# Start-up reordering: split first x load, interleaved QA/KA pieces, PE warm-up, and the sample-cache copy moved into the FFN phase

A Trainium2 kernel in Tile, reviewed for correctness before it was run.

## The reference

~~~python
import functools
import jax, jax.numpy as jnp
from jax import lax
import numpy as np
D_MODEL = 2048
BATCH = 1
SEQ = 256
DEPTH = 1
DEC_BATCH = 1
DEC_SEQ = 64
PAST_LEN = 512
CHUNK = 64
N_PREV_CHUNKS = 8
BAND_ROWS = N_PREV_CHUNKS * CHUNK
D_MIX = D_MODEL
D_ATTN = D_MIX // 2
D_MLSTM = D_MIX - D_ATTN
HEAD_DIM_A = 64
N_HEADS_A = D_ATTN // HEAD_DIM_A
HEAD_DIM_B = 128
N_HEADS_B = D_MLSTM // HEAD_DIM_B
REL_CLIP = 256
CONV_W = 4
D_FF = -(-8 * D_MODEL // (3 * 256)) * 256
D_IN_PROJ = 3 * D_ATTN + 4 * D_MLSTM + 2 * N_HEADS_B
DN_ALPHA = (2.0 * DEPTH) ** 0.25
DN_BETA = (8.0 * DEPTH) ** -0.25
kernel_name = 'hybrid_chunkband_mlstm_stream_step'
def layer_norm(x, g, b, eps=1e-5):
    xf = x.astype(jnp.float32)
    mu = jnp.mean(xf, axis=-1, keepdims=True)
    var = jnp.mean(jnp.square(xf - mu), axis=-1, keepdims=True)
    return ((xf - mu) * lax.rsqrt(var + eps) * g + b).astype(x.dtype)
def head_rms_norm(h, g, eps=1e-6):
    hf = h.astype(jnp.float32)
    hf = hf * lax.rsqrt(jnp.mean(hf * hf, axis=-1, keepdims=True) + eps)
    return (hf * g.reshape(h.shape[-2], h.shape[-1])).astype(h.dtype)
def split_in_proj(z):
    sizes = [D_ATTN, D_ATTN, D_ATTN, 2 * D_MLSTM, D_MLSTM, D_MLSTM, N_HEADS_B, N_HEADS_B]
    return jnp.split(z, [int(s) for s in np.cumsum(sizes)[:-1]], axis=-1)
def attend(q, k, v, bias, valid):
    s = jnp.einsum('bqhd,bkhd->bhqk', q, k).astype(jnp.float32) * (HEAD_DIM_A ** -0.5)
    s = s + bias[None].astype(jnp.float32)
    if valid is not None:
        s = jnp.where(valid[None, None, None, :], s, -jnp.inf)
    p = jax.nn.softmax(s, axis=-1)
    return jnp.einsum('bhqk,bkhd->bqhd', p.astype(v.dtype), v)
def chunk_band_attention_prompt(q, k, v, rel_bias):
    B, S, H, Dh = q.shape
    n_chunks = S // CHUNK
    band = BAND_ROWS + CHUNK
    pad = jnp.zeros((B, BAND_ROWS, H, Dh), k.dtype)
    k_pad = jnp.concatenate([pad, k], axis=1)
    v_pad = jnp.concatenate([pad, v], axis=1)
    rel = jnp.arange(CHUNK)[:, None] + BAND_ROWS - jnp.arange(band)[None, :]
    bias = rel_bias[:, jnp.clip(rel, -REL_CLIP, REL_CLIP) + REL_CLIP]
    def one_chunk(c):
        start = c * CHUNK
        qc = lax.dynamic_slice_in_dim(q, start, CHUNK, axis=1)
        kc = lax.dynamic_slice_in_dim(k_pad, start, band, axis=1)
        vc = lax.dynamic_slice_in_dim(v_pad, start, band, axis=1)
        valid = (start - BAND_ROWS + jnp.arange(band)) >= 0
        return attend(qc, kc, vc, bias, valid)
    out = lax.map(one_chunk, jnp.arange(n_chunks))
    out = jnp.moveaxis(out, 0, 1).reshape(B, S, H, Dh)
    n_keep = min(BAND_ROWS, S)
    return out, k[:, S - n_keep:], v[:, S - n_keep:]
def chunk_band_attention_sample(q, k, v, cache_k, cache_v, rel_bias):
    B, L, H, Dh = q.shape
    n_past = cache_k.shape[1]
    k_all = jnp.concatenate([cache_k.astype(k.dtype), k], axis=1)
    v_all = jnp.concatenate([cache_v.astype(v.dtype), v], axis=1)
    key_off = jnp.concatenate([jnp.arange(n_past) - n_past, jnp.arange(L)])
    rel = jnp.arange(L)[:, None] - key_off[None, :]
    bias = rel_bias[:, jnp.clip(rel, -REL_CLIP, REL_CLIP) + REL_CLIP]
    out = attend(q, k_all, v_all, bias, None)
    n_keep = min(BAND_ROWS, n_past + L)
    return out, k_all[:, n_past + L - n_keep:], v_all[:, n_past + L - n_keep:]
def mlstm_chunk(state, inputs):
    C, n, m = state
    q, k, v, ig, lf = inputs
    L = q.shape[1]
    F = jnp.cumsum(lf, axis=1)
    a = F + m[:, None, :]
    causal = jnp.tril(jnp.ones((L, L), dtype=bool))
    d = jnp.where(causal[None, :, :, None],
                  F[:, :, None, :] - F[:, None, :, :] + ig[:, None, :, :], -jnp.inf)
    m_t = jnp.maximum(a, jnp.max(d, axis=2))
    w_inter = jnp.exp(a - m_t)
    s = jnp.einsum('bthd,bjhd->btjh', q, k) * jnp.exp(d - m_t[:, :, None, :])
    num = jnp.einsum('btjh,bjhe->bthe', s, v) + w_inter[..., None] * jnp.einsum('bthd,bhde->bthe', q, C)
    den = jnp.sum(s, axis=2) + w_inter * jnp.einsum('bthd,bhd->bth', q, n)
    h = num / jnp.maximum(jnp.abs(den), jnp.exp(-m_t))[..., None]
    F_L = F[:, -1]
    g = F_L[:, None, :] - F + ig
    a_L = F_L + m
    m_new = jnp.maximum(a_L, jnp.max(g, axis=1))
    w_old = jnp.exp(a_L - m_new)
    w_k = jnp.exp(g - m_new[:, None, :])
    C_new = w_old[..., None, None] * C + jnp.einsum('bjh,bjhd,bjhe->bhde', w_k, k, v)
    n_new = w_old[..., None] * n + jnp.einsum('bjh,bjhd->bhd', w_k, k)
    return (C_new, n_new, m_new), h
def mlstm_mixer(qk_raw, v, i_pre, f_pre, conv_buf, state, w_conv, b_conv, b_igate, b_fgate):
    B, L, _ = qk_raw.shape
    qk_pad = jnp.concatenate([conv_buf.astype(qk_raw.dtype), qk_raw], axis=1)
    qk = b_conv + sum(qk_pad[:, j:j + L] * w_conv[j] for j in range(CONV_W))
    qk = jax.nn.silu(qk).astype(jnp.float32)
    q = qk[..., :D_MLSTM].reshape(B, L, N_HEADS_B, HEAD_DIM_B)
    k = qk[..., D_MLSTM:].reshape(B, L, N_HEADS_B, HEAD_DIM_B) * (HEAD_DIM_B ** -0.5)
    vf = v.astype(jnp.float32).reshape(B, L, N_HEADS_B, HEAD_DIM_B)
    ig = (i_pre + b_igate).astype(jnp.float32)
    lf = jax.nn.log_sigmoid((f_pre + b_fgate).astype(jnp.float32))
    state = tuple(s.astype(jnp.float32) for s in state)
    if L > CHUNK:
        n_chunks = L // CHUNK
        to_chunks = lambda t: jnp.moveaxis(t.reshape(B, n_chunks, CHUNK, *t.shape[2:]), 1, 0)
        new_state, h = lax.scan(mlstm_chunk, state, tuple(to_chunks(t) for t in (q, k, vf, ig, lf)))
        h = jnp.moveaxis(h, 0, 1).reshape(B, L, N_HEADS_B, HEAD_DIM_B)
    else:
        new_state, h = mlstm_chunk(state, (q, k, vf, ig, lf))
    return h, new_state, qk_pad[:, L:]
def trunk_layer(x, attention, conv_buf, mlstm_state, w_in, b_igate, b_fgate, w_conv, b_conv,
                g_attn_norm, g_mlstm_norm, w_out, ln1_g, ln1_b, w_ffn_gate, w_ffn_up, w_ffn_down,
                ln2_g, ln2_b):
    B, L, _ = x.shape
    z = x @ w_in
    qa, ka, va, qk_raw, vb, ob, ib, fb = split_in_proj(z)
    to_heads = lambda t: t.reshape(B, L, N_HEADS_A, HEAD_DIM_A)
    attn, new_k, new_v = attention(to_heads(qa), to_heads(ka), to_heads(va))
    h_b, new_state, new_conv = mlstm_mixer(qk_raw, vb, ib, fb, conv_buf, mlstm_state,
                                           w_conv, b_conv, b_igate, b_fgate)
    attn_out = head_rms_norm(attn, g_attn_norm).reshape(B, L, D_ATTN)
    mlstm_out = (head_rms_norm(h_b, g_mlstm_norm).reshape(B, L, D_MLSTM)
                 * jax.nn.sigmoid(ob)).astype(x.dtype)
    mix = jnp.concatenate([attn_out, mlstm_out], axis=-1) @ w_out
    x1 = layer_norm(DN_ALPHA * x + mix, ln1_g, ln1_b)
    ffn = (jax.nn.silu(x1 @ w_ffn_gate) * (x1 @ w_ffn_up)) @ w_ffn_down
    y = layer_norm(DN_ALPHA * x1 + ffn, ln2_g, ln2_b)
    return y, new_k, new_v, new_conv, new_state
def setup_inputs(seed: int = 0) -> dict:
    key = jax.random.key(seed)
    ks = jax.random.split(key, 24)
    nrm = lambda k, shape, scale: scale * jax.random.normal(k, shape, jnp.float32)
    band = min(BAND_ROWS, PAST_LEN)
    return {
        'x_prompt': nrm(ks[0], (BATCH, SEQ, D_MODEL), 1.0),
        'x_sample': nrm(ks[1], (DEC_BATCH, DEC_SEQ, D_MODEL), 1.0),
        'cache_attn_k': nrm(ks[2], (DEPTH, DEC_BATCH, band, N_HEADS_A, HEAD_DIM_A), 1.0),
        'cache_attn_v': nrm(ks[3], (DEPTH, DEC_BATCH, band, N_HEADS_A, HEAD_DIM_A), 1.0),
        'state_conv': nrm(ks[4], (DEPTH, DEC_BATCH, CONV_W - 1, 2 * D_MLSTM), 1.0),
        'state_mlstm_C': nrm(ks[5], (DEPTH, DEC_BATCH, N_HEADS_B, HEAD_DIM_B, HEAD_DIM_B), 0.3),
        'state_mlstm_n': nrm(ks[6], (DEPTH, DEC_BATCH, N_HEADS_B, HEAD_DIM_B), 0.3),
        'state_mlstm_m': nrm(ks[7], (DEPTH, DEC_BATCH, N_HEADS_B), 1.0),
        'w_in': nrm(ks[8], (DEPTH, D_MODEL, D_IN_PROJ), D_MODEL ** -0.5),
        'b_igate': nrm(ks[9], (DEPTH, N_HEADS_B), 0.5),
        'b_fgate': 3.0 + nrm(ks[10], (DEPTH, N_HEADS_B), 0.5),
        'w_conv': nrm(ks[11], (DEPTH, CONV_W, 2 * D_MLSTM), CONV_W ** -0.5),
        'b_conv': nrm(ks[12], (DEPTH, 2 * D_MLSTM), 0.01),
        'rel_bias': nrm(ks[13], (DEPTH, N_HEADS_A, 2 * REL_CLIP + 1), 0.5),
        'g_attn_norm': 1.0 + nrm(ks[14], (DEPTH, D_ATTN), 0.01),
        'g_mlstm_norm': 1.0 + nrm(ks[15], (DEPTH, D_MLSTM), 0.01),
        'w_out': nrm(ks[16], (DEPTH, D_MIX, D_MODEL), DN_BETA * D_MIX ** -0.5),
        'ln1_g': 1.0 + nrm(ks[17], (DEPTH, D_MODEL), 0.01),
        'ln1_b': nrm(ks[18], (DEPTH, D_MODEL), 0.01),
        'w_ffn_gate': nrm(ks[19], (DEPTH, D_MODEL, D_FF), D_MODEL ** -0.5),
        'w_ffn_up': nrm(ks[20], (DEPTH, D_MODEL, D_FF), D_MODEL ** -0.5),
        'w_ffn_down': nrm(ks[21], (DEPTH, D_FF, D_MODEL), DN_BETA * D_FF ** -0.5),
        'ln2_g': 1.0 + nrm(ks[22], (DEPTH, D_MODEL), 0.01),
        'ln2_b': nrm(ks[23], (DEPTH, D_MODEL), 0.01),
    }
def reference(x_prompt, x_sample, cache_attn_k, cache_attn_v, state_conv, state_mlstm_C,
              state_mlstm_n, state_mlstm_m, w_in, b_igate, b_fgate, w_conv, b_conv, rel_bias,
              g_attn_norm, g_mlstm_norm, w_out, ln1_g, ln1_b, w_ffn_gate, w_ffn_up, w_ffn_down,
              ln2_g, ln2_b):
    xp, xs = x_prompt, x_sample
    bp = x_prompt.shape[0]
    new_p, new_s = [], []
    for l in range(DEPTH):
        weights = (w_in[l], b_igate[l], b_fgate[l], w_conv[l], b_conv[l], g_attn_norm[l],
                   g_mlstm_norm[l], w_out[l], ln1_g[l], ln1_b[l], w_ffn_gate[l], w_ffn_up[l],
                   w_ffn_down[l], ln2_g[l], ln2_b[l])
        zero_conv = jnp.zeros((bp, CONV_W - 1, 2 * D_MLSTM), xp.dtype)
        zero_state = (jnp.zeros((bp, N_HEADS_B, HEAD_DIM_B, HEAD_DIM_B), jnp.float32),
                      jnp.zeros((bp, N_HEADS_B, HEAD_DIM_B), jnp.float32),
                      jnp.zeros((bp, N_HEADS_B), jnp.float32))
        attn_p = functools.partial(chunk_band_attention_prompt, rel_bias=rel_bias[l])
        xp, kp, vp, cp, (Cp, n_p, mp) = trunk_layer(xp, attn_p, zero_conv, zero_state, *weights)
        new_p.append((kp, vp, cp, Cp, n_p, mp))
        attn_s = functools.partial(chunk_band_attention_sample, cache_k=cache_attn_k[l],
                                   cache_v=cache_attn_v[l], rel_bias=rel_bias[l])
        xs, ks_, vs, cs, (Cs, n_s, ms) = trunk_layer(
            xs, attn_s, state_conv[l], (state_mlstm_C[l], state_mlstm_n[l], state_mlstm_m[l]), *weights)
        new_s.append((ks_, vs, cs, Cs, n_s, ms))
    k_p, v_p, conv_p, C_p, n_p, m_p = [jnp.stack(t) for t in zip(*new_p)]
    k_s, v_s, conv_s, C_s, n_s, m_s = [jnp.stack(t) for t in zip(*new_s)]
    return (xp, xs, k_p, v_p, conv_p, C_p, n_p, m_p, k_s, v_s, conv_s, C_s, n_s, m_s)
_first_inputs = setup_inputs
def setup_inputs(seed=0):
    import zlib
    import numpy as np
    out = dict(_first_inputs(seed))
    spreads = {}
    factors = {'state_mlstm_n': 3.548,
     'b_conv': 3.002,
     'g_attn_norm': 8.0,
     'g_mlstm_norm': 8.0,
     'ln1_g': 5.414,
     'ln1_b': 5.459,
     'ln2_g': 5.662,
     'ln2_b': 5.757}
    for name, (base, spread) in spreads.items():
        noise = np.random.default_rng([zlib.crc32(name.encode()), seed]).standard_normal(out[name].shape)
        drawn = base * np.exp(spread * noise) if base else spread * noise
        out[name] = __import__('jax').numpy.asarray(drawn.astype(out[name].dtype))
    for name, factor in factors.items():
        out[name] = (out[name] * factor).astype(out[name].dtype)
    return out
_narrow_inputs = setup_inputs
def setup_inputs(seed=0):
    out = dict(_narrow_inputs(seed))
    wider = {'g_attn_norm': 5.67,
     'g_mlstm_norm': 10.44,
     'ln1_g': 4.68,
     'ln1_b': 4.74,
     'ln2_g': 6.34,
     'ln2_b': 6.37}
    for name, times in wider.items():
        mean = out[name].mean()
        out[name] = (mean + times * (out[name] - mean)).astype(out[name].dtype)
    return out
_drawn_inputs = setup_inputs
def setup_inputs(seed=0):
    import zlib
    import numpy as np
    out = dict(_drawn_inputs(seed))
    spreads = {}
    factors = {}
    for name, (base, spread) in spreads.items():
        noise = np.random.default_rng([zlib.crc32(name.encode()), seed]).standard_normal(out[name].shape)
        drawn = base * np.exp(spread * noise) if base else spread * noise
        out[name] = __import__('jax').numpy.asarray(drawn.astype(out[name].dtype))
    for name, factor in factors.items():
        out[name] = (out[name] * factor).astype(out[name].dtype)
    return out
~~~

## The kernel before

This version passed the check below.

Parts that the change does not touch are left out, as marked.

~~~python
import numpy as np
import concourse.bacc as _bacc
import concourse.bass as bass
import concourse.tile as tile
from concourse import mybir
from concourse.bass_utils import run_bass_kernel_spmd
from concourse.masks import make_identity
F32 = mybir.dt.float32
F32R = mybir.dt.float32r
I32 = mybir.dt.int32
AF = mybir.ActivationFunctionType
ALU = mybir.AluOpType
AX = mybir.AxisListType
PE = mybir.EngineType.PE
ACT = mybir.EngineType.Activation
DVE = mybir.EngineType.DVE
P = 128
DM = 2048
KT = DM // P
SP = 256
SS = 64
T = SP + SS
PAST = 512
BAND = PAST + SS
HA = 16
HB = 8
DFF = 5632
FT = DFF // P
ALPHA = 2.0 ** 0.25
LOOKAHEAD = 2
PIECE = 1024
TOK = [(0, 128), (128, 128), (256, 64)]
QA, KA, VA, QR, KR, VB, OB, IB = 0, 1024, 2048, 3072, 4096, 5120, 6144, 7168
CP0, CS0, CW = 3, 262, 326
CO = CW - 3
QS0 = 259
class Piece:
    def __init__(self, src, nk, ncol, rhs, first, last, done, group, perm):
        self.src, self.nk, self.ncol, self.rhs = src, nk, ncol, rhs
        self.first, self.last, self.done = first, last, done
        self.group, self.perm = group, perm
def build(tc, I, O):
    nc = tc.nc
# ... lines 44 to 47 left out
def _build(tc, nc, I, O, es):
    const = es.enter_context(tc.tile_pool(name="const", bufs=1))
    big = es.enter_context(tc.tile_pool(name="big", bufs=1))
    wp = es.enter_context(tc.tile_pool(name="wp", bufs=1))
    dp = es.enter_context(tc.tile_pool(name="dp", bufs=1, space=bass.MemoryType.DRAM))
    pp = es.enter_context(tc.tile_pool(name="pp", bufs=1, space=bass.MemoryType.PSUM))
    def mm_tile():
        return pp.tile([P, 512], F32, tag="mm", bufs=4, name="mm")
    def w_tile():
        return pp.tile([P, 512], F32, tag="w", bufs=4, name="w")
    V, S, G, TE = nc.vector, nc.scalar, nc.gpsimd, nc.tensor
    xq = []
    xp = I["x_prompt"].rearrange("(n p) d -> p n d", p=P)
    xs = I["x_sample"]
    def load_x(q):
        t = big.tile([P, 3, 512], F32, tag="Ba" if q < 2 else "Bb", bufs=2, name="xq")
        nc.sync.dma_start(out=t[:, 0:2, :], in_=xp[:, :, q * 512:(q + 1) * 512])
        nc.sync.dma_start(out=t[0:SS, 2, :], in_=xs[:, q * 512:(q + 1) * 512])
        xq.append(t)
    ident = const.tile([P, P], F32, name="ident")
    make_identity(nc, ident)
    plan = []
    raws = []
    loaded = []
    def load_piece():
        pc = plan[len(raws)]
        raw = wp.tile([P, PIECE], F32, tag="raw", bufs=4, name="raw")
        nc.sync.dma_start(
            out=raw[:, 0:pc.nk * pc.ncol].rearrange("p (k c) -> p k c", k=pc.nk), in_=pc.src)
        raws.append(raw)
    def split_piece(between=None):
        i = len(loaded)
        pc, raw = plan[i], raws[i]
        raws[i] = None
        n = pc.nk * pc.ncol
        hi = wp.tile([P, PIECE], F32R, tag="hi", bufs=3, name="hi")
        if pc.perm:
            lo = None
            r3 = raw[:, 0:n].rearrange("p (k c) -> p k c", k=pc.nk)
            h3 = hi[:, 0:n].rearrange("p (k c) -> p k c", k=pc.nk)
            S.copy(h3, r3)
            for d0, s0 in ((0, 112), (32, 120)):
                S.copy(h3[:, :, d0:d0 + 8], r3[:, :, s0:s0 + 8])
                V.tensor_tensor(out=h3[:, :, d0 + 64:d0 + 72], in0=r3[:, :, s0:s0 + 8],
                                in1=h3[:, :, d0:d0 + 8].bitcast(F32), op=ALU.subtract)
        else:
            lo = wp.tile([P, PIECE], F32R, tag="lo", bufs=3, name="lo")
            for j, m in enumerate((0, n // 2) if between else (0,)):
                if j:
                    between()
                cs = slice(m, m + n // 2 if between else n)
                S.copy(hi[:, cs], raw[:, cs])
                V.tensor_tensor(out=lo[:, cs], in0=raw[:, cs], in1=hi[:, cs].bitcast(F32),
                                op=ALU.subtract)
        loaded.append((hi, lo))
    active = []
    def spawn(gen, delay=0):
        active.append([gen, delay])
    def advance():
        for ent in list(active):
            if ent[1] > 0:
                ent[1] -= 1
                continue
            try:
                next(ent[0])
            except StopIteration:
                active.remove(ent)
    def flush():
        while active:
            advance()
    state = {"i": 0}
    hooks = {}
    def run_plan(upto, ahead=LOOKAHEAD):
        while state["i"] < upto:
            i = state["i"]
            pc = plan[i]
            while len(raws) <= min(i + LOOKAHEAD + 1, len(plan) - 1):
                load_piece()
            while len(loaded) <= min(i + ahead, upto, len(plan) - 1):
                split_piece()
            hi, lo = loaded[i]
            loaded[i] = None
            nct = pc.ncol // P
            if pc.first:
                pc.group["ps"] = [mm_tile() for _ in range(nct)]
            ps = pc.group["ps"]
            for c in range(nct):
                if (i, c) in hooks:
                    hooks[(i, c)]()
                for k in range(pc.nk):
                    sl = slice(k * pc.ncol + c * P, k * pc.ncol + (c + 1) * P)
                    xh, xl = pc.rhs(k)
                    st = pc.first and k == 0
                    en = pc.last and k == pc.nk - 1
                    o = ps[c][:, 0:xh.shape[-1]]
                    TE.matmul(o, hi[:, sl], xl, start=st, stop=False)
                    TE.matmul(o, hi[:, sl], xh, start=False, stop=en and pc.perm)
                    if not pc.perm:
                        TE.matmul(o, lo[:, sl], xh, start=False, stop=en)
            if pc.last:
                pc.done(ps)
            advance()
            state["i"] += 1
    def strip_pieces(w, col0, ncol, rhs, done, krows=KT, perm=False):
        kper = PIECE // ncol
        group = {}
        out = []
        for k0 in range(0, krows, kper):
            nk = min(kper, krows - k0)
            src = w[k0 * P:(k0 + nk) * P, col0:col0 + ncol].rearrange("(k p) c -> p k c", p=P)
            out.append(Piece(src, nk, ncol, (lambda k, k0=k0: rhs(k0 + k)), k0 == 0,
                             k0 + nk == krows, done, group, perm))
        return out
    def add_strip(*args, **kw):
        plan.extend(strip_pieces(*args, **kw))
    xhi = big.tile([P, KT, T], F32R, tag="A", bufs=2, name="xhi")
    xlo = big.tile([P, KT, T], F32R, tag="A", bufs=2, name="xlo")
    def x_rhs(k):
        return xhi[:, k, :], xlo[:, k, :]
    def transpose_x(q, k0=0, k1=4):
        for kk in range(k0, k1):
            k = q * 4 + kk
            ps = w_tile()
            for i, (t0, n) in enumerate(TOK):
                TE.transpose(ps[:, t0:t0 + n], xq[q][0:n, i, kk * P:(kk + 1) * P], ident[0:n, 0:n])
            S.copy(xhi[:, k, :], ps[:, 0:T])
            V.tensor_tensor(out=xlo[:, k, :], in0=ps[:, 0:T], in1=xhi[:, k, :].bitcast(F32),
                            op=ALU.subtract)
    mctx = tc.tile_pool(name="mx", bufs=1)
    mx = mctx.__enter__()
    pcol = const.tile([P, P], F32, name="pcol")
    pcol2 = const.tile([P, 56], F32, name="pcol2")
    def load_params():
        ra = mx.tile([P, P], F32, tag="cn", bufs=2, name="ra")
# ... lines 182 to 184 left out
        rb = mx.tile([P, P], F32, tag="cn", bufs=2, name="rb")
# ... lines 186 to 189 left out
        G.dma_start(out=rb[48:56, :], in_=I["state_mlstm_n"])
        ps = w_tile()
        TE.transpose(ps[:, 0:P], ra, ident)
        TE.transpose(ps[:, P:P + 56], rb[0:56, :], ident[0:56, 0:56])
        V.tensor_copy(pcol, ps[:, 0:P])
        V.tensor_copy(pcol2, ps[:, P:P + 56])
        V.tensor_scalar(pcol2[:, 8:16], pcol2[:, 8:16], 0.5, None, ALU.mult)
    def wconv(j, t):
        return pcol[:, j * 16 + t:j * 16 + t + 1]
# ... lines 199 to 201 left out
    def rsqrt(out, u, n, m, tag):
        pool = const
        a = pool.tile([P, 8], F32, tag="rs_a" + tag, name="rs_a")[0:n, 0:m]
        h = pool.tile([P, 8], F32, tag="rs_h" + tag, name="rs_h")[0:n, 0:m]
        V.tensor_scalar(out.bitcast(I32), u.bitcast(I32), -0.5, 1597463007.0, ALU.mult, ALU.add)
        V.tensor_scalar(h, u, -0.5, None, ALU.mult)
        for _ in range(3):
            V.tensor_tensor(out=a, in0=out, in1=out, op=ALU.mult)
            V.tensor_tensor(out=a, in0=a, in1=h, op=ALU.mult)
            V.scalar_tensor_tensor(out=out, in0=a, scalar=1.5, in1=out, op0=ALU.add, op1=ALU.mult)
    fdram = dp.tile([HA, 640], F32, name="fdram")
    def load_bias_rows():
        fr = mx.tile([HA, 640], F32, tag="tz", bufs=2, name="fr")
# ... lines 215 to 218 left out
    def mix_tiles():
        for nm in ("ah", "al"):
            mixbuf[nm] = big.tile([P, 8, T], F32R, tag="Ba", bufs=2, name="mix_" + nm)
    def mix_tiles_b():
        for nm in ("bh", "bl"):
            mixbuf[nm] = big.tile([P, 8, T], F32R, tag="Bb", bufs=2, name="mix_" + nm)
    qbd = [const.tile([P, 5, P], F32, name="qbd%d" % i) for i in range(2)]
    obd = [const.tile([P, 5, P], F32, name="obd%d" % i) for i in range(2)]
    vt1 = [const.tile([P, 3, 129], F32, name="vt%d" % i) for i in range(2)]
# ... lines 228 to 233 left out
    def attn_loads(u):
        a = {}
        u1 = big.tile([P, 8 * T], F32, tag="Bb", bufs=2, name="u1")
        u2 = big.tile([P, 8 * T], F32, tag="Bb", bufs=2, name="u2")
# ... lines 238 to 240 left out
        a["pt"] = [((0, u2[:, 1024:2240]),), ((960, u2[:, 2240:2496]), (0, u1[:, 0:960]))]
        cs = slice(u * 256, (u + 1) * 256)
        G.dma_start(out=a["ck"], in_=I["cache_attn_k"][:, cs].rearrange("(n p) c -> p n c", p=P))
        G.dma_start(out=a["cv"], in_=I["cache_attn_v"][:, cs].rearrange("(n p) c -> p n c", p=P))
        a["tz"] = []
        for i in range(2):
            tz = mx.tile([P, BAND], F32, tag="tz", bufs=2, name="tz")
            for s in range(2):
# ... lines 249 to 251 left out
                G.dma_start(out=tz[s * 64:(s + 1) * 64, :], in_=src)
            a["tz"].append(tz)
        a["ktok"] = mx.tile([P, 3, 256], F32, tag="ktok", bufs=1, name="ktok")
        a["vtok"] = mx.tile([P, 3, 256], F32, tag="vtok", bufs=1, name="vtok")
        a["kT"] = [None, None]
        a["vT"] = [None, None]
        attn[u] = a
    def qa_done(u, ps):
        for i in range(2):
            z = ps[i][:, 0:T].rearrange("p (c q) -> p c q", q=64)
            S.mul(qbd[i][0:64, :, 0:64], z[0:64], 0.125)
            S.mul(qbd[i][64:128, :, 64:128], z[64:128], 0.125)
    def ka_done(u, ps):
        for i in range(2):
            kT = mx.tile([P, SP + BAND], F32, tag="kT", bufs=2, name="kT")
            S.copy(kT[:, 0:SP], ps[i][:, 0:SP])
            V.tensor_copy(kT[:, SP + PAST:SP + BAND], ps[i][:, SP:T])
            attn[u]["kT"][i] = kT
    def va_done(u, ps):
        for i in range(2):
            vT = mx.tile([P, T], F32, tag="vT", bufs=2, name="vT")
            S.copy(vT, ps[i][:, 0:T])
            attn[u]["vT"][i] = vT
        for i in range(2):
            spawn(attn_gen(u, i), 2 * i)
    def attn_gen(u, i):
# ... lines 278 to 312 left out
        mxs = mx.tile([P, 6], F32, tag="mxs", bufs=2, name="mxs")
        sm = mx.tile([P, 5], F32, tag="sm", bufs=2, name="sm")
# ... lines 315 to 352 left out
        rs = mx.tile([P, 5], F32, tag="rs", bufs=2, name="rs")
        V.reciprocal(rs, sm)
        ot = mx.tile([P, 5, 64], F32, tag="ot", bufs=2, name="ot")
        V.tensor_tensor(out=ot, in0=ox[:, 0:T].rearrange("p (c d) -> p c d", d=64),
                        in1=rs.unsqueeze(2).to_broadcast([P, 5, 64]), op=ALU.mult)
        sq = mx.tile([P, 5, 64], F32, tag="sq", bufs=1, name="sq")
        S.activation(sq, ot, AF.Square)
        u5 = mx.tile([P, 5], F32, tag="u5", bufs=2, name="u5")
        V.tensor_reduce(u5, sq, axis=AX.X, op=ALU.add)
        V.tensor_scalar(u5, u5, 1.0 / 64, 1e-6, ALU.mult, ALU.add)
        rr = mx.tile([P, 5], F32, tag="rr", bufs=2, name="rr")
# ... lines 364 to 386 left out
    gd_m = dp.tile([HB, T], F32, name="gd_m")
    gd_w = dp.tile([1, HB], F32, name="gd_w")
    def load_gate_consts():
        bg = const.tile([HB, 4], F32, name="bg")
# ... lines 391 to 394 left out
        ones = const.tile([HB, T], F32, name="ones8")
        G.memset(ones, 1.0)
        gate["ones"] = ones
    SEG = ((0, SP), (SP, T))
    KSC = 0.5 * 128.0 ** -0.5
    def gates_done(ps):
        bg, ones = gate["bg"], gate["ones"]
        def t8(nm):
            return mx.tile([HB, T], F32, tag="hst", bufs=8, name=nm)
# ... lines 404 to 413 left out
        F, M = t8("F"), t8("M")
# ... lines 415 to 417 left out
        st = mx.tile([P, T], F32, tag="oth", bufs=2, name="gst")
# ... lines 419 to 435 left out
        wi = mx.tile([HB, SS], F32, tag="g8_wi", name="wi")
        S.activation(wi, nM[:, SP:T], AF.Exp, bias=bg[:, 2:3])
        V.tensor_scalar(st[96:104, SP:T], wi, 0.5, None, ALU.mult)
        wo = mx.tile([HB, 1], F32, tag="g8_wo", name="wo")
        V.tensor_copy(wo, wi[:, SS - 1:SS])
        G.dma_start(out=gd_w.rearrange("o h -> h o"), in_=wo)
        mn = mx.tile([HB, 2], F32, tag="g8_mn", name="mn")
# ... lines 443 to 447 left out
    def gates_gen(st):
# ... lines 449 to 453 left out
        gc = const.tile([P, 3, P], F32, name="gcol")
# ... lines 455 to 457 left out
        wob = const.tile([P, HB], F32, name="wob")
# ... lines 459 to 461 left out
    ncv = const.tile([P, 2, 3, 16], F32, name="ncv")
    nnw = const.tile([P, 2, HB], F32, name="nnw")
    hst = {}
    def qk_done(u, kind, ps):
        for i in range(2):
            t = (8 if kind == "k" else 0) + 2 * u + i
            raw = mx.tile([P, CW], F32, tag="craw", bufs=2, name="craw")
# ... lines 469 to 474 left out
            acc = mx.tile([P, CO], F32, tag="cacc", bufs=1, name="cacc")
# ... lines 476 to 479 left out
            th = mx.tile([P, CO], F32, tag="cth", bufs=1, name="cth")
            S.activation(th, acc, AF.Tanh, scale=0.5)
            y = mx.tile([P, CO], F32, tag="conv" + kind, bufs=2, name="cy")
            V.scalar_tensor_tensor(out=y, in0=th, scalar=1.0, in1=acc, op0=ALU.add, op1=ALU.mult)
            ml[(kind, 2 * u + i)] = y
    def vb_done(u, ps):
        for i in range(2):
            vT = mx.tile([P, T], F32, tag="vT", bufs=2, name="mvT")
# ... lines 488 to 491 left out
    def mlstm_gen(h, i):
# ... lines 493 to 495 left out
        nM = mx.tile([P, T], F32, tag="nMb", bufs=2, name="nMb")
        G.dma_start(out=nM, in_=gd_m[h:h + 1, :].to_broadcast([P, T]))
        cn = mx.tile([P, 129], F32, tag="cn", bufs=2, name="cn")
        G.dma_start(out=cn[:, 0:128], in_=I["state_mlstm_C"][h])
        V.tensor_copy(cn[:, 128:129], pcol2[:, N_ST + h:N_ST + h + 1])
        ps = w_tile()
        for j, (t0, n) in enumerate(TOK):
            TE.transpose(ps[0:n, j * P:(j + 1) * P], vT[:, t0:t0 + n], ident)
        V.tensor_copy(vt[:, 0:2, 0:P], ps[:, 0:256].rearrange("p (n c) -> p n c", c=P))
        V.tensor_copy(vt[0:SS, 2, 0:P], ps[0:SS, 256:384])
        wkv = mx.tile([P, 3, 129], F32, tag="wkv", bufs=2, name="wkv")
        for j, (t0, n) in enumerate(TOK):
            V.tensor_scalar(wkv[0:n, j, :], vt[0:n, j, :], gc[0:n, j, 32 + h:33 + h], None, ALU.mult)
        E = mx.tile([P, 448], F32, tag="E", bufs=2, name="E")
        S.activation(E[:, 0:256], nM[:, 0:256], AF.Exp, bias=gc[:, 0, h:h + 1])
        S.activation(E[:, 256:384], nM[:, 128:256], AF.Exp, bias=gc[:, 1, h:h + 1])
        S.activation(E[0:SS, 384:448], nM[0:SS, SP:T], AF.Exp, bias=gc[0:SS, 2, h:h + 1])
        for n, c0, w in ((P, 0, P), (P, 256, P), (SS, 384, SS)):
            G.affine_select(out=E[0:n, c0:c0 + w], in_=E[0:n, c0:c0 + w], pattern=[[1, w]],
                            compare_op=ALU.is_ge, fill=0.0, base=0, channel_multiplier=-1)
        yield
        ps = w_tile()
        TE.matmul(ps[:, 0:256], k[:, 0:128], q[:, 0:256], start=True, stop=True)
        TE.matmul(ps[:, 256:384], k[:, 128:256], q[:, 128:256], start=True, stop=True)
        TE.matmul(ps[0:SS, 384:448], k[:, QS0:CO], q[:, QS0:CO], start=True, stop=True)
        sT = E
        for n, c0, c1 in ((P, 0, 384), (SS, 384, 448)):
            V.scalar_tensor_tensor(out=sT[0:n, c0:c1], in0=ps[0:n, c0:c1],
                                   scalar=0.25 * 128.0 ** -0.5, in1=E[0:n, c0:c1],
                                   op0=ALU.mult, op1=ALU.mult)
        pk = w_tile()
        for j, (t0, n) in enumerate(TOK):
            t1 = QS0 if j == 2 else t0
            TE.transpose(pk[0:n, j * P:(j + 1) * P], k[:, t1:t1 + n], ident)
        kt = mx.tile([P, 3, P], F32, tag="mkt", bufs=2, name="mkt")
        S.copy(kt[:, 0:2, :], pk[:, 0:256].rearrange("p (n c) -> p n c", c=P))
        S.copy(kt[0:SS, 2, :], pk[0:SS, 256:384])
        yield
        yield
        pn = w_tile()
        pc = w_tile()
        n0, n1, n2 = pn[:, 0:129], pn[:, 129:258], pn[0:SS, 258:387]
        with tc.manual_schedule(engines={PE}):
            TE.matmul(n0, sT[:, 0:128], vt[:, 0, :], start=True, stop=True)
            TE.matmul(n1, sT[:, 128:256], vt[:, 0, :], start=True, stop=False)
            TE.matmul(n1, sT[:, 256:384], vt[:, 1, :], start=False, stop=True)
            TE.matmul(n2, sT[0:SS, 384:448], vt[0:SS, 2, :], start=True, stop=True)
            TE.matmul(pc[0:SS, 0:129], q[:, QS0:CO], cn, start=True, stop=True)
            TE.matmul(pc[:, 129:258], kt[:, 0, :], wkv[:, 0, :], start=True, stop=False)
            TE.matmul(pc[:, 129:258], kt[:, 1, :], wkv[:, 1, :], start=False, stop=True)
            TE.matmul(pc[:, 258:387], kt[0:SS, 2, :], wkv[0:SS, 2, :], start=True, stop=True)
        nd = mx.tile([P, 3, 129], F32, tag="nd", bufs=2, name="nd")
        V.tensor_copy(nd[:, 0:2, :], pn[:, 0:258].rearrange("p (n c) -> p n c", c=129))
        it = mx.tile([SS, 129], F32, tag="it", bufs=1, name="it")
        S.mul(it, pc[0:SS, 0:129], gc[0:SS, 2, 96 + h:97 + h])
        V.tensor_tensor(out=nd[0:SS, 2, :], in0=n2, in1=it, op=ALU.add)
        cw = mx.tile([P, 2, 129], F32, tag="cw", bufs=2, name="cw")
        S.copy(cw[:, 0, :], pc[:, 129:258])
        V.scalar_tensor_tensor(out=cw[:, 1, :], in0=cn, scalar=gate["wob"][:, h:h + 1],
                               in1=pc[:, 258:387], op0=ALU.mult, op1=ALU.add)
# ... lines 556 to 558 left out
        d = mx.tile([P, 3], F32, tag="d", bufs=2, name="d")
        ss = mx.tile([P, 3], F32, tag="ss", bufs=2, name="ss")
        rr = mx.tile([P, 3], F32, tag="rr3", bufs=2, name="rr3")
# ... lines 562 to 569 left out
        junk = mx.tile([P, P], F32, tag="junk", bufs=1, name="junk")
        for j, (t0, n) in enumerate(TOK):
            S.activation(junk[0:n, :], nd[0:n, j, 0:128], AF.Square, scale=d[0:n, j:j + 1],
                         accum_out=ss[0:n, j:j + 1])
# ... lines 574 to 576 left out
        hn = nd[:, :, 0:128]
        for j, (t0, n) in enumerate(TOK):
            V.tensor_scalar(hn[0:n, j, :], nd[0:n, j, 0:128], rr[0:n, j:j + 1], None, ALU.mult)
        yield
        yield
        yield
        ph = w_tile()
        for j, (t0, n) in enumerate(TOK):
            TE.transpose(ph[:, t0:t0 + n], hn[0:n, j, :], ident[0:n, 0:n])
        ht = mx.tile([P, T], F32, tag="hst", bufs=8, name="hst")
        S.mul(ht, ph[:, 0:T], pcol2[:, G_ML + h:G_ML + h + 1])
        hst[h] = ht
    def ob_done(u, ps):
        for i in range(2):
            h = 2 * u + i
            if "bh" not in mixbuf:
                mix_tiles_b()
            while h not in hst:
                advance()
            th = mx.tile([P, T], F32, tag="oth", bufs=2, name="oth")
            S.activation(th, ps[i][:, 0:T], AF.Tanh, scale=0.5)
            m = th
            V.scalar_tensor_tensor(out=m, in0=th, scalar=1.0, in1=hst[h], op0=ALU.add, op1=ALU.mult)
            hi, lo = mixbuf["bh"][:, h, :], mixbuf["bl"][:, h, :]
            S.copy(hi, m)
            V.tensor_tensor(out=lo, in0=m, in1=hi.bitcast(F32), op=ALU.subtract)
    def state_rows():
        ps = w_tile()
        TE.transpose(ps[0:96, 0:P], ncv.rearrange("p s j t -> p (s j t)"), ident)
        TE.transpose(ps[0:16, P:2 * P], nnw.rearrange("p s h -> p (s h)"), ident)
        sr = mx.tile([96, 2, P], F32, tag="sr", name="sr")
        S.copy(sr[:, 0, :], ps[0:96, 0:P])
        S.copy(sr[0:16, 1, :], ps[0:16, P:2 * P])
        for s, nm in enumerate(("prompt", "sample")):
            G.dma_start(out=O["new_conv_" + nm].rearrange("j (t f) -> (j t) f", f=P),
                        in_=sr[s * 48:(s + 1) * 48, 0, :])
            G.dma_start(out=O["new_n_" + nm], in_=sr[s * 8:(s + 1) * 8, 1, :])
    W = I["w_in"]
    def strip(col, done):
        add_strip(W, col, 256, x_rhs, done)
    def A(u):
        strip(QA + u * 256, lambda ps: (attn_loads(u), qa_done(u, ps)))
        strip(KA + u * 256, lambda ps: ka_done(u, ps))
        strip(VA + u * 256, lambda ps: va_done(u, ps))
    def M(u):
        strip(QR + u * 256, lambda ps: qk_done(u, "q", ps))
        strip(KR + u * 256, lambda ps: qk_done(u, "k", ps))
        if u == 0:
            add_strip(W, IB + 16 - P, P, x_rhs, gates_done, perm=True)
        strip(VB + u * 256, lambda ps: vb_done(u, ps))
    def Oo(u):
        strip(OB + u * 256, lambda ps: ob_done(u, ps))
    A(0); M(0); A(1); M(1); A(2); M(2); A(3); M(3)
    for u in range(4):
        Oo(u)
    n_in = len(plan)
    def mix_rhs(k):
        a = "a" if k < 8 else "b"
        return mixbuf[a + "h"][:, k % 8, :], mixbuf[a + "l"][:, k % 8, :]
    late = {}
    def out_done(s, ps):
# ... lines 638 to 641 left out
        for i in range(2):
            c = 2 * s + i
            g1 = pcol2[:, L1G + c:L1G + c + 1]
            hi, lo = x1["h"][:, c, 0:T], x1["l"][:, c, 0:T]
            S.mul(hi, y[:, c, :], g1)
            V.scalar_tensor_tensor(out=lo, in0=y[:, c, :], scalar=g1, in1=hi.bitcast(F32),
                                   op0=ALU.mult, op1=ALU.subtract)
        if s == 4:
            sqrt_table(ps[0][:, 0:1])
        if s < 7:
            spawn(stat_gen(s, None), 1)
        else:
            spawn(x1_gen(), 1)
    def residual():
        y = late["y"]
        for c in range(KT):
            S.mul(y[:, c, :], xhi[:, c, :].bitcast(F32), ALPHA)
            V.scalar_tensor_tensor(out=y[:, c, :], in0=xlo[:, c, :].bitcast(F32), scalar=ALPHA,
                                   in1=y[:, c, :], op0=ALU.mult, op1=ALU.add)
    def stat_gen(s, keep):
        y, st = late["y"], late["st"]
        pa, pb = w_tile(), w_tile()
        dst = (pa[:, 0:256], pa[:, 256:512], pb[0:SS, 0:256])
        for j, (t0, n) in enumerate(TOK):
            for i in range(2):
                TE.transpose(dst[j][:, i * P:(i + 1) * P], y[:, 2 * s + i, t0:t0 + n], ident)
        for j, (t0, n) in enumerate(TOK):
            V.bn_stats(st[0:n, j, s, :], dst[j])
        if keep is not None:
            cs = slice(s * 256, (s + 1) * 256)
            S.copy(keep[0][:, :, cs], pa.rearrange("p (n c) -> p n c", c=256))
            S.copy(keep[1][:, cs], dst[2])
            for j in range(2):
                G.tensor_tensor(out=keep[0][:, j, cs], in0=keep[0][:, j, cs], in1=late["g2"][:, cs],
                                op=ALU.mult)
            G.tensor_tensor(out=keep[1][:, cs], in0=keep[1][:, cs], in1=late["g2"][0:SS, cs],
                            op=ALU.mult)
        return
        yield
    eps = const.tile([P, 1], F32, name="eps")
    G.memset(eps, 1e-5)
    def sqrt_table(after):
        d = const.tile([P, 1], F32, tag="sqd", name="sqd")
        S.activation(d, after, AF.Sqrt, bias=eps, scale=0.0)
    def norm_stats():
        st = late["st"]
        mv = const.tile([P, 3, 2], F32, tag="mv", bufs=2, name="mv")
        V.memset(mv, 1.0)
        for j, (t0, n) in enumerate(TOK):
            V.bn_aggr(mv[0:n, j, :], st[0:n, j, :, :].rearrange("p c s -> p (c s)"))
        return mv
    def norm_rsqrt(mv):
        sd = const.tile([P, 3], F32, tag="sd", name="sd")
        S.activation(sd, mv[:, :, 1], AF.Sqrt, bias=eps)
        h = const.tile([P, 3], F32, tag="rnh", name="rnh")
        V.tensor_scalar(h, mv[:, :, 1], 1e-5, -0.5, ALU.add, ALU.mult)
        rn = const.tile([P, 3], F32, tag="rn", bufs=2, name="rn")
        V.reciprocal(rn, sd)
        a = const.tile([P, 3], F32, tag="rna", name="rna")
# ... lines 701 to 704 left out
    for s in range(8):
        add_strip(I["w_out"], s * 256, 256, mix_rhs, lambda ps, s=s: out_done(s, ps))
    n_out = len(plan)
    x1 = {}
    def x1_rhs(k):
# ... lines 710 to 712 left out
    def yg_tiles():
        x1["h"] = big.tile([P, KT, T + 2], F32R, tag="A", bufs=2, name="x1h")
        x1["l"] = big.tile([P, KT, T + 2], F32R, tag="A", bufs=2, name="x1l")
        gb = pcol2[:, L1G:L1G + 32].rearrange("p (t k) -> p k t", k=KT)
        S.copy(x1["h"][:, :, T:T + 2], gb)
        V.tensor_tensor(out=x1["l"][:, :, T:T + 2], in0=gb,
                        in1=x1["h"][:, :, T:T + 2].bitcast(F32), op=ALU.subtract)
    def norm_product(ps):
        gb = late["pool"].tile([P, 2], F32, tag="gb", bufs=4, name="gb")
        S.copy(gb, ps[:, T:T + 2])
        t = late["pool"].tile([P, T], F32, tag="hf", bufs=2, name="np")
        V.tensor_tensor(out=t, in0=ps[:, 0:T], in1=late["r"], op=ALU.mult)
# ... lines 725 to 728 left out
    def gate_done(u, ps):
        for i in range(2):
            sg = late["pool"].tile([P, T], F32, tag="sg", bufs=3, name="sg")
            if u == 0:
                t, b = norm_product(ps[i])
                S.activation(sg, t, AF.Silu, bias=b)
            else:
                S.activation(sg, ps[i][:, 0:T], AF.Silu)
            hbuf[("sg", 2 * u + i)] = sg
    def up_done(u, ps):
        for i in range(2):
            f = 2 * u + i
            g = f // 8
            if f % 8 == 0:
                tag = "Ba" if g % 2 == 0 else "Bb"
                hbuf[("h", g)] = big.tile([P, 8, T], F32R, tag=tag, bufs=2, name="hh")
                hbuf[("l", g)] = big.tile([P, 8, T], F32R, tag=tag, bufs=2, name="hl")
# ... lines 746 to 749 left out
            else:
                hf = late["pool"].tile([P, T], F32, tag="hf", bufs=2, name="hf")
                V.tensor_tensor(out=hf, in0=ps[i][:, 0:T], in1=hbuf[("sg", f)], op=ALU.mult)
            hi, lo = hbuf[("h", g)][:, f % 8, :], hbuf[("l", g)][:, f % 8, :]
            S.copy(hi, hf)
            V.tensor_tensor(out=lo, in0=hf, in1=hi.bitcast(F32), op=ALU.subtract)
    NG = (FT + 7) // 8
    def down_done(g, s, ps):
# ... lines 758 to 760 left out
        for i in range(2):
            c = 2 * s + i
            V.scalar_tensor_tensor(out=y[:, c, :], in0=y[:, c, :], scalar=ALPHA if g == 0 else 1.0,
                                   in1=ps[i][:, 0:T], op0=ALU.mult, op1=ALU.add)
        if g == NG - 1:
            if s == 0:
                late["ytp"] = big.tile([P, 2, DM], F32, tag="A", bufs=2, name="ytp")
                late["yts"] = big.tile([SS, DM], F32, tag="A", bufs=2, name="yts")
            if s < 7:
                spawn(stat_gen(s, (late["ytp"], late["yts"])), 1)
    def gate_up(u):
        rhs = x1_rhs if u else yg_rhs
        a = strip_pieces(I["w_ffn_gate"], u * 256, 256, rhs, lambda ps: gate_done(u, ps))
        b = strip_pieces(I["w_ffn_up"], u * 256, 256, rhs, lambda ps: up_done(u, ps))
        if u == 0:
            for pa, pb in zip(a, b):
                plan.extend((pa, pb))
        else:
            plan.extend(a + b)
    def down(g):
        nk = min(8, FT - g * 8)
        def rhs(k):
            return hbuf[("h", g)][:, k, :], hbuf[("l", g)][:, k, :]
        for s in range(8):
            add_strip(I["w_ffn_down"][g * 8 * P:(g * 8 + nk) * P, :], s * 256, 256, rhs,
                      lambda ps, s=s: down_done(g, s, ps), krows=nk)
    for g in range(NG):
        for u in range(g * 4, min(g * 4 + 4, FT // 2)):
            gate_up(u)
        if g > 0:
            down(g - 1)
    down(NG - 1)
    for q in range(4):
        load_x(q)
        load_piece()
    with tc.manual_schedule(engines={PE, ACT, DVE}):
        transpose_x(0, 0, 2)
        split_piece(lambda: transpose_x(0, 2, 4))
        for q in range(1, 4):
            hooks[(q - 1, 1)] = lambda q=q: transpose_x(q)
        run_plan(3, 1)
    load_params()
    load_bias_rows()
    load_gate_consts()
    init_static()
    mix_tiles()
    for nm in ("k", "v"):
        G.dma_start(out=O["new_%s_sample" % nm][0:PAST - SS, :], in_=I["cache_attn_" + nm][SS:PAST, :])
    run_plan(n_in)
    flush()
    state_rows()
    mctx.__exit__(None, None, None)
    late["pool"] = lp = es.enter_context(tc.tile_pool(name="late", bufs=1, reuse_waits="tile"))
    late["y"] = y = lp.tile([P, KT, T], F32, name="y")
    late["st"] = lp.tile([P, 3, 8, 6], F32, tag="st", bufs=2, name="st")
    late["g2"] = lp.tile([P, DM], F32, name="g2")
    ln2 = {nm: I["ln2_" + nm].rearrange("(o d) -> o d", o=1) for nm in ("g", "b")}
    G.dma_start(out=late["g2"], in_=ln2["g"].to_broadcast([P, DM]))
    gr = lp.tile([5, DM], F32, name="gr")
    G.dma_start(out=gr[0:3, :], in_=ln2["g"].to_broadcast([3, DM]))
    G.dma_start(out=gr[3:5, :], in_=ln2["b"].to_broadcast([2, DM]))
    g5 = lp.tile([5, DM], F32R, name="g5")
    gl = lp.tile([5, DM], F32R, name="gl")
    S.copy(g5, gr)
    V.tensor_tensor(out=gl, in0=gr, in1=g5.bitcast(F32), op=ALU.subtract)
    for k in (1, 4):
        G.dma_start(out=g5[k:k + 1, :].bitcast(F32), in_=gl[k:k + 1, :].bitcast(F32))
    residual()
    yg_tiles()
    def x1_gen():
        for _ in stat_gen(7, None):
            pass
        bc = [w_tile(), w_tile()]
        def spread(dst, col):
            for j, (t0, n) in enumerate(TOK):
                TE.matmul(dst[:, t0:t0 + n], col[0:n, j:j + 1].to_broadcast([n, P]),
                          ident[0:n, 0:n], start=True, stop=True)
        mv = norm_stats()
        rn = norm_rsqrt(mv)
        late["st"] = lp.tile([P, 3, 8, 6], F32, tag="st", bufs=2, name="st")
# ... lines 841 to 843 left out
        mu = lp.tile([P, T], F32, name="mu")
        S.copy(mu, bc[0][:, 0:T])
        r = late["r"] = lp.tile([P, T], F32, name="r")
        S.copy(r, bc[1][:, 0:T])
        nmr = late["nmr"] = lp.tile([P, T], F32, name="nmr")
        V.scalar_tensor_tensor(out=nmr, in0=mu, scalar=-1.0, in1=r,
                               op0=ALU.mult, op1=ALU.mult)
        for c in range(KT):
            if c % 2 == 0:
                yield
            t1 = lp.tile([P, T], F32, tag="t1", bufs=3, name="t1")
            g1, b1 = pcol2[:, L1G + c:L1G + c + 1], pcol2[:, L1B + c:L1B + c + 1]
            hi, lo = x1["h"][:, c, 0:T], x1["l"][:, c, 0:T]
            G.tensor_tensor(out=t1, in0=y[:, c, :], in1=mu, op=ALU.subtract)
            V.tensor_tensor(out=t1, in0=t1, in1=r, op=ALU.mult)
            S.activation(y[:, c, :], t1, AF.Identity, bias=b1, scale=g1)
            S.copy(hi, y[:, c, :])
            V.tensor_tensor(out=lo, in0=y[:, c, :], in1=hi.bitcast(F32), op=ALU.subtract)
    run_plan(len(plan))
    flush()
    with tc.high_priority():
        for _ in stat_gen(7, (late["ytp"], late["yts"])):
            pass
        mv = norm_stats()
        rn = norm_rsqrt(mv)
        nb = lp.tile([P, 3], F32, name="nb")
        V.scalar_tensor_tensor(out=nb, in0=mv[:, :, 0], scalar=-1.0, in1=rn,
                               op0=ALU.mult, op1=ALU.mult)
        c5 = lp.tile([P, 3, 5], F32, name="c5")
        G.memset(c5, 1.0)
        nbh = lp.tile([P, 3], F32R, name="nbh")
        V.tensor_copy(nbh, nb)
        S.copy(c5[:, :, 0:2], nb.unsqueeze(2).to_broadcast([P, 3, 2]))
        V.tensor_tensor(out=c5[:, :, 2], in0=nb, in1=nbh.bitcast(F32), op=ALU.subtract)
        ps = w_tile()
        for j in range(3):
            TE.transpose(ps[0:5, j * P:(j + 1) * P], c5[:, j, :], ident)
        r5 = lp.tile([5, 3, P], F32R, name="r5")
        S.copy(r5, ps[0:5, 0:3 * P].rearrange("p (n c) -> p n c", c=P))
    for j, (t0, n) in enumerate(TOK):
        v = late["ytp"][:, j, :] if j < 2 else late["yts"]
        dst = O["y_prompt"][t0:t0 + n, :] if j < 2 else O["y_sample"]
        for part in range(4):
            cs = slice(part * 512, (part + 1) * 512)
            ps = w_tile()
            TE.matmul(ps, r5[:, j, :], g5[:, cs], start=True, stop=True)
            V.scalar_tensor_tensor(out=v[0:n, cs], in0=v[0:n, cs], scalar=rn[0:n, j:j + 1],
                                   in1=ps[0:n, :], op0=ALU.mult, op1=ALU.add)
            nc.sync.dma_start(out=dst[:, cs], in_=v[0:n, cs])
IN_SHAPES = dict(
    x_prompt=(SP, DM), x_sample=(SS, DM), cache_attn_k=(PAST, 1024), cache_attn_v=(PAST, 1024),
    state_conv=(3, 2048), state_mlstm_C=(HB, P, P), state_mlstm_n=(HB, P), state_mlstm_m=(HB,),
    w_in=(DM, 7184), b_igate=(HB,), b_fgate=(HB,), w_conv=(4, 2048), b_conv=(2048,),
# ... lines 897 to 899 left out
OUT_SHAPES = [
# ... lines 901 to 904 left out
    ("new_m_prompt", (HB,), (1, 1, HB)),
    ("new_k_sample", (PAST, 1024), (1, 1, PAST, HA, 64)), ("new_v_sample", (PAST, 1024), (1, 1, PAST, HA, 64)),
    ("new_conv_sample", (3, 2048), (1, 1, 3, 2048)),
    ("new_C_sample", (HB, P, P), (1, 1, HB, P, P)), ("new_n_sample", (HB, P), (1, 1, HB, P)),
    ("new_m_sample", (HB,), (1, 1, HB))]
def kernel(**inputs):
    nc = _bacc.Bacc("TRN2", target_bir_lowering=False, num_devices=1)
    arrays, I, O = {}, {}, {}
    for name, shape in IN_SHAPES.items():
        arrays[name] = np.ascontiguousarray(np.asarray(inputs[name]).reshape(shape))
        I[name] = nc.dram_tensor(name, shape, F32, kind="ExternalInput").ap()
    for name, shape, _ in OUT_SHAPES:
        O[name] = nc.dram_tensor(name, shape, F32, kind="ExternalOutput").ap()
# ... lines 918 to 923 left out
~~~

## The change

The change lets the tensor engine start earlier. The first quarter of x arrives in two halves, the first weight pieces are half-size, and the QA and KA strips of head group 0 alternate so that each transposed block of x feeds two matmul groups. Nine dummy matmuls on a zero tile warm the PE clock while the first loads are in flight. The DRAM-to-DRAM copies of the old K/V cache leave the busy start-up and are issued in 112-row blocks during the FFN.

~~~diff
--- before.py
+++ after.py
@@ -58,15 +58,19 @@
     V, S, G, TE = nc.vector, nc.scalar, nc.gpsimd, nc.tensor
     xq = []
     xp = I["x_prompt"].rearrange("(n p) d -> p n d", p=P)
     xs = I["x_sample"]
-    def load_x(q):
-        t = big.tile([P, 3, 512], F32, tag="Ba" if q < 2 else "Bb", bufs=2, name="xq")
-        nc.sync.dma_start(out=t[:, 0:2, :], in_=xp[:, :, q * 512:(q + 1) * 512])
-        nc.sync.dma_start(out=t[0:SS, 2, :], in_=xs[:, q * 512:(q + 1) * 512])
-        xq.append(t)
+    def load_x(q, c0=0, c1=512):
+        if c0 == 0:
+            xq.append(big.tile([P, 3, 512], F32, tag="Ba" if q < 2 else "Bb", bufs=2, name="xq"))
+        t = xq[q]
+        nc.sync.dma_start(out=t[:, 0:2, c0:c1], in_=xp[:, :, q * 512 + c0:q * 512 + c1])
+        if c0 == 0:
+            nc.sync.dma_start(out=t[0:SS, 2, :], in_=xs[:, q * 512:(q + 1) * 512])
     ident = const.tile([P, P], F32, name="ident")
     make_identity(nc, ident)
+    idle = const.tile([P, P], F32, name="idle")
+    V.memset(idle, 0.0)
     plan = []
     raws = []
     loaded = []
     def load_piece():
@@ -74,9 +78,9 @@
         raw = wp.tile([P, PIECE], F32, tag="raw", bufs=4, name="raw")
         nc.sync.dma_start(
             out=raw[:, 0:pc.nk * pc.ncol].rearrange("p (k c) -> p k c", k=pc.nk), in_=pc.src)
         raws.append(raw)
-    def split_piece(between=None):
+    def split_piece():
         i = len(loaded)
         pc, raw = plan[i], raws[i]
         raws[i] = None
         n = pc.nk * pc.ncol
@@ -91,15 +95,11 @@
                 V.tensor_tensor(out=h3[:, :, d0 + 64:d0 + 72], in0=r3[:, :, s0:s0 + 8],
                                 in1=h3[:, :, d0:d0 + 8].bitcast(F32), op=ALU.subtract)
         else:
             lo = wp.tile([P, PIECE], F32R, tag="lo", bufs=3, name="lo")
-            for j, m in enumerate((0, n // 2) if between else (0,)):
-                if j:
-                    between()
-                cs = slice(m, m + n // 2 if between else n)
-                S.copy(hi[:, cs], raw[:, cs])
-                V.tensor_tensor(out=lo[:, cs], in0=raw[:, cs], in1=hi[:, cs].bitcast(F32),
-                                op=ALU.subtract)
+            S.copy(hi[:, 0:n], raw[:, 0:n])
+            V.tensor_tensor(out=lo[:, 0:n], in0=raw[:, 0:n], in1=hi[:, 0:n].bitcast(F32),
+                            op=ALU.subtract)
         loaded.append((hi, lo))
     active = []
     def spawn(gen, delay=0):
         active.append([gen, delay])
@@ -147,14 +147,16 @@
             if pc.last:
                 pc.done(ps)
             advance()
             state["i"] += 1
-    def strip_pieces(w, col0, ncol, rhs, done, krows=KT, perm=False):
+    def strip_pieces(w, col0, ncol, rhs, done, krows=KT, perm=False, lead=()):
         kper = PIECE // ncol
         group = {}
         out = []
-        for k0 in range(0, krows, kper):
-            nk = min(kper, krows - k0)
+        k0 = nk = 0
+        while k0 + nk < krows:
+            k0 += nk
+            nk = lead[len(out)] if len(out) < len(lead) else min(kper, krows - k0)
             src = w[k0 * P:(k0 + nk) * P, col0:col0 + ncol].rearrange("(k p) c -> p k c", p=P)
             out.append(Piece(src, nk, ncol, (lambda k, k0=k0: rhs(k0 + k)), k0 == 0,
                              k0 + nk == krows, done, group, perm))
         return out
@@ -614,10 +616,17 @@
     W = I["w_in"]
     def strip(col, done):
         add_strip(W, col, 256, x_rhs, done)
     def A(u):
-        strip(QA + u * 256, lambda ps: (attn_loads(u), qa_done(u, ps)))
-        strip(KA + u * 256, lambda ps: ka_done(u, ps))
+        lead = () if u else (2, 2)
+        qs = strip_pieces(W, QA + u * 256, 256, x_rhs,
+                          lambda ps: (attn_loads(u), qa_done(u, ps)), lead=lead)
+        ks = strip_pieces(W, KA + u * 256, 256, x_rhs, lambda ps: ka_done(u, ps), lead=lead)
+        if u == 0:
+            for pair in zip(qs, ks):
+                plan.extend(pair)
+        else:
+            plan.extend(qs + ks)
         strip(VA + u * 256, lambda ps: va_done(u, ps))
     def M(u):
         strip(QR + u * 256, lambda ps: qk_done(u, "q", ps))
         strip(KR + u * 256, lambda ps: qk_done(u, "k", ps))
@@ -789,24 +798,30 @@
             gate_up(u)
         if g > 0:
             down(g - 1)
     down(NG - 1)
-    for q in range(4):
+    load_x(0, 0, 256)
+    load_piece()
+    load_piece()
+    load_x(0, 256, 512)
+    load_piece()
+    load_piece()
+    for q in range(1, 4):
         load_x(q)
-        load_piece()
     with tc.manual_schedule(engines={PE, ACT, DVE}):
+        warm = w_tile()
+        for _ in range(9):
+            TE.matmul(warm[:, 0:P], idle, idle, start=True, stop=True)
         transpose_x(0, 0, 2)
-        split_piece(lambda: transpose_x(0, 2, 4))
+        hooks[(1, 0)] = lambda: transpose_x(0, 2, 4)
         for q in range(1, 4):
-            hooks[(q - 1, 1)] = lambda q=q: transpose_x(q)
-        run_plan(3, 1)
+            hooks[(2 * q + 1, 1)] = lambda q=q: transpose_x(q)
+        run_plan(9, 1)
     load_params()
     load_bias_rows()
     load_gate_consts()
     init_static()
     mix_tiles()
-    for nm in ("k", "v"):
-        G.dma_start(out=O["new_%s_sample" % nm][0:PAST - SS, :], in_=I["cache_attn_" + nm][SS:PAST, :])
     run_plan(n_in)
     flush()
     state_rows()
     mctx.__exit__(None, None, None)
@@ -858,8 +873,16 @@
             V.tensor_tensor(out=t1, in0=t1, in1=r, op=ALU.mult)
             S.activation(y[:, c, :], t1, AF.Identity, bias=b1, scale=g1)
             S.copy(hi, y[:, c, :])
             V.tensor_tensor(out=lo, in0=y[:, c, :], in1=hi.bitcast(F32), op=ALU.subtract)
+    upto = n_out + 32
+    for nm in ("k", "v"):
+        for r in range(0, PAST - SS, 112):
+            run_plan(upto)
+            tc.keep_in_program_order(G.dma_start(
+                out=O["new_%s_sample" % nm][r:r + 112, :],
+                in_=I["cache_attn_" + nm][SS + r:SS + r + 112, :]))
+            upto += 8
     run_plan(len(plan))
     flush()
     with tc.high_priority():
         for _ in stat_gen(7, (late["ytp"], late["yts"])):
~~~

## The check

The check is the build for the chip, then a run in the instruction-level simulator with its race detector on. The run must end, and the outputs must be finite and agree with the reference within bounds. The ways it can end:

A. it passes
B. a data race: two accesses to the same memory (SBUF, PSUM or DRAM) that nothing orders, a PSUM bank conflict among them
C. a semaphore race: a wait that different increments can meet, or an increment or clear that is not ordered with a wait and can change what the wait sees
D. deadlock or hang: instructions wait on each other for ever, whether the build finds the cycle, the simulator stops, or the run times out
E. NaN or inf turns up in an output or on the way
F. wrong values: finite, but they differ from the reference by more than the check allows
G. a read of memory that was never written or still holds another tile's data, or an access out of bounds
H. the build refuses the kernel: no space, an operand or instruction that the hardware rules do not allow, or a check of the builder such as low-precision accumulation
I. the chip stops the program with an error

## The review, before the run

**Piece lists.** With `lead=(2, 2)`, `strip_pieces` gives (k0, nk) = (0,2), (2,2), (4,4), (8,4), (12,4). `first` and `last` are right, and the other strips are cut as before. `zip(qs, ks)` makes the plan q0 k0 q1 k1 q2 k2 q3 k3 q4 k4, at indices 0 to 9.

**Hooks.**
- `(1, 0)` makes x tiles 2–3 before piece 2.
- `(3, 1)`, `(5, 1)` and `(7, 1)` make quarters 1, 2 and 3 before pieces 4, 6 and 8.
- Every x tile is written before it is read.

**PSUM.** Two open groups take 2 + 2 `mm` tiles of `bufs=4`. Each tile is its own bank, so one group's `start=True` cannot clear the other's written bits (the Trainium skill, "PSUM — Partial Sum Buffer"). VA needs a slot only after `qa_done` has read QA's. `warm` is written by PE alone and then released; `idle` is memset first.

**Weight buffers.** Four pieces are loaded up front into `raw` `bufs=4`. Piece 4 reuses a slot after piece 0's split. `hi`/`lo` `bufs=3` with `ahead=1` form no cycle in the manual order.

**x loads.** The halves cover columns 0–255 and 256–511. The sample rows arrive whole on the `c0 == 0` call.

**Cache copy.** 4 × 112 = 448 rows, the same range as before and disjoint from the 64 new rows. The last `upto` used is `n_out + 88`, inside the plan.

**Least trusted: `run_plan(9, 1)`.** It executes pieces 0 to 8. Piece 8 is q4, with k0 + nk = 12 + 4 = 16, so `pc.last` is true and `pc.done(ps)` runs `(attn_loads(0), qa_done(0, ps))`. That happens inside the manual block, ahead of `load_params()`, `load_bias_rows()` and `init_static()`. The old `run_plan(3, 1)` stopped before piece 3, QA's last, so this callback came after all of them. All hooks are finished by piece 7, so 8 would have sufficed.

Consequences:
1. `attn_loads` fills `tz` ([P, 576], one 64-row block per head) from a `src` in the omitted lines. The 640-wide `fdram` table is evidently its source: 640 = 576 + 64, the span a shifted bias matrix needs. `fdram` is filled by `load_bias_rows` through `fr`. The four `tz` DMAs of u = 0 are now traced before any write of `fdram`. Dependencies follow program order, so no read-after-write edge can exist. The later write becomes a write-after-read instead. The read is of a DRAM tile with no content. If it got through, NaN bias would reach four heads.
2. `fr` shares tag `tz`, `bufs=2`. It now queues behind both `tz` tiles of u = 0. If the early read is made to wait for `fdram` to be written, then `fdram` waits for `fr`, `fr` for `tz`, and `tz` for `fdram`: a build-time cycle. If the read does not wait, `attn_gen(0, i)` eventually frees the slots.
3. `qa_done` writes the diagonal blocks of `qbd` before `init_static()`, which presumably clears that tile. A whole-tile memset there would erase q for four heads and give finite wrong attention. This comes behind item 1 in order of appearance.

Nothing visible closes item 1: `load_bias_rows()` has one call, and it stands after `run_plan(9, 1)`. The first symptom should be the read of unwritten `fdram`. A slot deadlock or NaN are the alternatives, depending on how the tool treats that read.

Chances: A 8%, B 3%, C 1%, D 16%, E 18%, F 7%, G 40%, H 6%, I 1%.

Forecast: G

## The result

The version produced NaN or inf.

~~~text
NonfiniteError: fdram_83 has 36864 nan elements, 100%
~~~

## The repair

A later version passed the same check. Against the failing version:

~~~diff
--- before.py
+++ after.py
@@ -809,19 +809,19 @@
         load_x(q)
     with tc.manual_schedule(engines={PE, ACT, DVE}):
         warm = w_tile()
         for _ in range(9):
             TE.matmul(warm[:, 0:P], idle, idle, start=True, stop=True)
         transpose_x(0, 0, 2)
         hooks[(1, 0)] = lambda: transpose_x(0, 2, 4)
         for q in range(1, 4):
             hooks[(2 * q + 1, 1)] = lambda q=q: transpose_x(q)
-        run_plan(9, 1)
+        run_plan(8, 1)
     load_params()
     load_bias_rows()
     load_gate_consts()
     init_static()
     mix_tiles()
     run_plan(n_in)
     flush()
     state_rows()
     mctx.__exit__(None, None, None)
~~~

## Why

**The fault.** `run_plan(9, 1)` runs one piece too many before the set-up calls that follow it. It executes plan entries 0 to 8.

With `lead=(2, 2)`, `strip_pieces` cuts the 16 k-rows of QA into five pieces of 2, 2, 4, 4 and 4 rows, and KA likewise. `for pair in zip(qs, ks)` interleaves them, so QA's pieces are entries 0, 2, 4, 6 and 8. Entry 8 starts at k0 = 12 with nk = 4. Since 12 + 4 = 16, its `last` is true, and `if pc.last: pc.done(ps)` fires inside `run_plan(9, 1)`.

That callback is `(attn_loads(u), qa_done(u, ps))` with u = 0. `attn_loads` issues `G.dma_start(out=tz[s * 64:(s + 1) * 64, :], in_=src)`. The line that forms `src` is left out, but the message names `fdram`, declared as `fdram = dp.tile([HA, 640], F32, name="fdram")`. The routine meant to fill it, `load_bias_rows()`, is called only after the `with` block. The reads therefore precede any write in program order. Tile takes its dependencies from that order, so the later write can only be held behind the reads.

**The number.** Each such DMA writes 64 rows of `BAND` = 512 + 64 = 576 columns, and 64 × 576 = 36864. That is exactly the count in "fdram_83 has 36864 nan elements, 100%". The table itself holds only 16 × 640 = 10240 elements, so the count is that of one DMA's source pattern, whose rows must overlap. Rows shifted by one element each would span 576 + 63 = 639 of the 640 columns. That all of them are NaN fits a table with nothing written yet, since the simulator fills unwritten memory with NaN.

**Why the earlier kernel passed.** There QA had four pieces, entries 0 to 3, and `run_plan(3, 1)` stopped before entry 3. The callback ran in `run_plan(n_in)`, after `load_bias_rows()`.

**The repair.** Its one changed line, `run_plan(8, 1)`, removes the fault. Entries 0 to 7 run in the manual block. None of them is a last piece, and the last hook, `(7, 1)`, still fires there. Entry 8 and its callback move into `run_plan(n_in)`, after `load_params()`, `load_bias_rows()`, `load_gate_consts()` and `init_static()`. This restores the true order of write and read, so it is a cure and does not merely quiet the check.

The PE warm-up, the split x load and the moved cache copy are unchanged by the repair, and that version passed. They are not the cause.

**Not settled.** `qa_done` also writes `qbd` ahead of `init_static()` in the failing version. If `init_static()` clears that tile, q would have been erased; its body is left out and the run ended on the NaN, with no comparison of values shown. `fr` also sat behind the two `tz` tiles of u = 0 on tag `tz`, `bufs=2`. The simulator reached the DMA, so the build found no slot cycle there. The repair ends both orders.

## On a chip

Yes, by the code: the bias rows for head group 0 would be fetched before anything filled `fdram`, so attention would use whatever that DRAM held. No page or run shows what that would be, so the result might be NaN or plausible wrong numbers.

## The review in hindsight

The review named the cause but chose another letter, G for E. The deciding step was computing "k0 + nk = 12 + 4 = 16" for entry 8 and seeing that `pc.done(ps)` then runs ahead of `load_bias_rows()`. It also inferred `fdram` as the source from 640 = 576 + 64, and noted that 8 would have sufficed, which is the repair.

The step that went wrong is "The first symptom should be the read of unwritten `fdram`", taken as a refusal. `fdram`, `gd_m` and `gd_w` are the tiles visibly requested from `dp`, none of them is visibly written before that point, and nothing suggests that the bytes of `fdram` belonged to an earlier tile. For never-written memory the simulator supplies NaN, and here, with `fdram` a DRAM tile read as F32, it is the non-finite check on the DMA's source that speaks first. The review left this open with "depending on how the tool treats that read" but weighted it wrongly. Its conditional "NaN bias would reach four heads" was not put to the test, because the tool stopped at the source operand.

## What to carry to other kernels

When pieces of a plan are re-cut or interleaved, recompute which index carries the `last` flag, and list what its callback reads. Any count such as `run_plan(n)` that stands before set-up calls must stop short of the first callback that needs them. Tile orders accesses as the program traces them, so a read traced before its producer gets no wait for it. In the simulator a never-written source can show up as 100% NaN at the first read, and matching the reported element count to an access pattern helps to narrow down the instruction; here the `tz` loads of both tiles and both halves share that count.
